# A change to a kernel

A Trainium2 kernel in Tile. Each change is traced through the code before it is run; then its result is given, and at the end why.

## The inputs

From the reference program:

~~~python
D_MODEL = 1024
BATCH = 1
SEQ = 512
DEPTH = 2
DEC_BATCH = 8
DEC_SEQ = 4
PAST_LEN = 1024
PAGE_SIZE = 128
N_HEADS_RET = 4
HD_RET = 128
D_RET = N_HEADS_RET * HD_RET
N_HEADS_ATT = 8
HD_ATT = 64
D_ATT = N_HEADS_ATT * HD_ATT
D_MIX = D_RET + D_ATT
D_IN = 4 * D_RET + 3 * D_ATT
SPLITS = (D_RET, 2 * D_RET, 3 * D_RET, 4 * D_RET, 4 * D_RET + D_ATT, 4 * D_RET + 2 * D_ATT)
DIL_PATTERNS = ((128, 1), (512, 4), (2048, 16))
WIN_MAX = 2048
RET_CHUNK = 128
D_FF = 2816
CONV_W = 3
ROPE_THETA = 10000.0
EPS = 1e-6
kernel_name = "hybrid_retention_dilated_attn_convffn_step"
_drawn_inputs = setup_inputs
def setup_inputs(seed: int = 0) -> dict:
    key = jax.random.key(seed)
    ks = jax.random.split(key, 20)
    f32 = jnp.float32
    nrm = lambda k, shape, scale: scale * jax.random.normal(k, shape, f32)
    w_ctx = min(WIN_MAX, PAST_LEN)
    return {
        "x_prompt": nrm(ks[0], (BATCH, SEQ, D_MODEL), 1.0),
        "x_sample": nrm(ks[1], (DEC_BATCH, DEC_SEQ, D_MODEL), 1.0),
        "cache_win_k": nrm(ks[2], (DEPTH, DEC_BATCH, w_ctx, N_HEADS_ATT, HD_ATT), 1.0),
        "cache_win_v": nrm(ks[3], (DEPTH, DEC_BATCH, w_ctx, N_HEADS_ATT, HD_ATT), 1.0),
        "state_ret": nrm(ks[4], (DEPTH, DEC_BATCH, N_HEADS_RET, HD_RET, HD_RET), 0.5),
        "state_conv": nrm(ks[5], (DEPTH, DEC_BATCH, CONV_W - 1, 2 * D_FF), 0.5),
        "norm1_w": 1.0 + nrm(ks[6], (DEPTH, D_MODEL), 0.02),
        "w_in": nrm(ks[7], (DEPTH, D_MODEL, D_IN), D_MODEL ** -0.5),
        "ret_gn_w": 1.0 + nrm(ks[8], (DEPTH, D_RET), 0.02),
        "w_out": nrm(ks[9], (DEPTH, D_MIX, D_MODEL), D_MIX ** -0.5),
        "norm2_w": 1.0 + nrm(ks[10], (DEPTH, D_MODEL), 0.02),
        "w_up": nrm(ks[11], (DEPTH, D_MODEL, 2 * D_FF), D_MODEL ** -0.5),
        "conv_w": nrm(ks[12], (DEPTH, CONV_W, 2 * D_FF), CONV_W ** -0.5),
        "conv_b": nrm(ks[13], (DEPTH, 2 * D_FF), 0.02),
        "w_down": nrm(ks[14], (DEPTH, D_FF, D_MODEL), D_FF ** -0.5),
        "final_norm_w": 1.0 + nrm(ks[15], (D_MODEL,), 0.02),
    }
def setup_inputs(seed=0):
    import zlib
    import numpy as np
    out = dict(_drawn_inputs(seed))
    spreads = {}
    factors = {'ret_gn_w': 4.656, 'final_norm_w': 8.177, 'conv_b': 4.267}
    for name, (base, spread) in spreads.items():
        noise = np.random.default_rng([zlib.crc32(name.encode()), seed]).standard_normal(out[name].shape)
        drawn = base * np.exp(spread * noise) if base else spread * noise
        out[name] = __import__('jax').numpy.asarray(drawn.astype(out[name].dtype))
    for name, factor in factors.items():
        out[name] = (out[name] * factor).astype(out[name].dtype)
    return out
~~~

## The kernel

This version passes the check below. Parts that the changes do not touch are left out, as marked.

~~~python
from contextlib import ExitStack
import numpy as np
import concourse.bass as bass
import concourse.tile as tile
from concourse import mybir
from concourse._compat import with_exitstack
F32 = mybir.dt.float32
F32R = mybir.dt.float32r
AF = mybir.ActivationFunctionType
OP = mybir.AluOpType
PSUM = bass.MemoryType.PSUM
DEPTH, D, SEQ, NB, T = 2, 1024, 512, 8, 4
PAST = 1024
NT = SEQ + NB * T
HC = NT // 2
PC = SEQ // 2
SC = NB * T // 2
KB = D // 128
ZB = 28
FB = 22
GROUPS = ((0, 5), (5, 10), (10, 14), (14, 18), (18, 22))
EPS = 1e-6
NEG = -1e30
BLK = 562
NBLK = 51
DECAY = [float(np.exp(np.float32(128.0) * np.log1p(-np.exp2(np.float32(-5.0 - h))))) for h in range(4)]
DECAY_S = [float(np.exp(np.float32(4.0) * np.log1p(-np.exp2(np.float32(-5.0 - h))))) for h in range(4)]
CONST = {}
_at = 0
for _n, _w in (("ident", 128), ("pbias", 512), ("sbias", 640), ("nbias", 64), ("dmask", 512), ("qdec", 512),
               ("kdec", 4), ("dmask_s", 128), ("kdec_s", 4), ("qdec_s", 16), ("own", 8)):
    CONST[_n] = (_at, _w)
    _at += _w
NCONST = _at
P_CONV, P_NORM, P_GN = 0, 352, 392
NPAR = 400
SEM = {"pe": 0.22, "act": 0.2, "dve": 0.14, "pool": 0.08, "sp": 0.1}
def need(kind, *aps, banks=0):
    return kind, aps, banks
def free_size(ap):
    n = 1
    for d in ap.shape[1:]:
        n *= d
    return n
class Clock:
    def __init__(self):
        self.now = dict.fromkeys(SEM, 0.0)
        self.dma = 0.0
        self.wrote, self.used = {}, {}
    @staticmethod
    def key(ap):
        return ap.tensor.name
    def when(self, eng, aps):
        t = 0.0
        for ap in aps:
            e, end = self.wrote.get(self.key(ap), (eng, 0.0))
            t = max(t, end if e == eng else end + SEM[eng])
        return t
    def issue(self, eng, outs, ins, cost):
        t = max(self.now[eng], self.when(eng, ins))
        for o in outs:
            for e, end in (self.wrote.get(self.key(o), (eng, 0.0)), self.used.get(self.key(o), (eng, 0.0))):
                if e != eng:
                    t = max(t, end + SEM[eng])
        end = t + cost
        self.now[eng] = end
        for i in ins:
            self.used[self.key(i)] = (eng, end)
        for o in outs:
            self.wrote[self.key(o)] = (eng, end)
class Engine:
    def __init__(self, clock, kind, eng):
        self.clock, self.kind, self.eng = clock, kind, eng
    def __getattr__(self, method):
        f = getattr(self.eng, method)
        def call(*args, **kw):
            aps = [a for a in args if isinstance(a, bass.AP)]
            named = {k: a for k, a in kw.items() if isinstance(a, bass.AP)}
            outs, ins = aps[:1], aps[1:] + [a for k, a in named.items() if k != "accum_out"]
            if "accum_out" in named:
                outs.append(named["accum_out"])
            if method == "tensor_tensor_reduce":
                outs.append(ins.pop())
            self.charge(method, outs, ins, args, kw)
            return f(*args, **kw)
# ... lines 86 to 112 left out
PACE = 0.4
URGENT = ("evac", "norm", "tail", "ffn", "feed")
class Stream:
    def __init__(self, clock, share):
        self.clock = clock
        self.credit = 0.0
        self.share = share
        self.gens = []
        self.banks = 4
        self.block = 0
    def spawn(self, gen, name, first=None):
        g = [gen, name, first or need("if", lambda: True)]
        if name == "norm":
            self.gens.insert(0, g)
        else:
            self.gens.append(g)
    def _run(self, g):
        t = self.clock.now["pe"]
        try:
            g[2] = next(g[0])
        except StopIteration:
            self.gens.remove(g)
        self.credit -= self.clock.now["pe"] - t
    def _ready(self, g, now):
        kind, aps, banks = g[2]
        if kind == "if":
            return aps[0]()
        if banks > self.banks:
            return False
        if kind == "pe":
            return self.clock.when(kind, aps) <= now
        idle = g[1] in URGENT or self.clock.now[kind] <= now + 0.6
        return idle and self.clock.when(kind, aps) <= now + 0.25
    def one(self, gated):
# ... lines 147 to 157 left out
        return piece is not None
    def pump(self, cost=0.0):
        self.credit = min(self.credit + self.share * cost, 4.0)
        while self.one(True):
            pass
    def before(self, aps):
        while self.clock.when("pe", aps) > self.clock.now["pe"] and self.one(False):
            pass
    def until(self, cond):
        while not cond():
            if not self.one(False):
                wait = [g for g in self.gens if g[2][0] != "if" and g[2][2] <= self.banks]
                self._run(min(wait, key=lambda g: self.clock.when(g[2][0], g[2][1])))
    def drain(self, name):
        self.until(lambda: not any(g[1].startswith(name) for g in self.gens))
@with_exitstack
def trunk(ctx: ExitStack, tc: tile.TileContext, xin, w_in, w_out, w_up, w_down, kc, vc, s0, sctx_d, params_d,
# ... lines 175 to 177 left out
    pe, act, dve, pool, sp = (Engine(clock, k, e) for k, e in (
        ("pe", nc.tensor), ("act", nc.scalar), ("dve", nc.vector), ("pool", nc.gpsimd), ("sp", nc.sync)))
    cpool = ctx.enter_context(tc.tile_pool(name="consts", bufs=1))
    wpool = ctx.enter_context(tc.tile_pool(name="weights", bufs=1))
    work = ctx.enter_context(tc.tile_pool(name="work", bufs=1))
    psum = ctx.enter_context(tc.tile_pool(name="psum", bufs=1, space=PSUM))
    ctx.enter_context(tc.manual_schedule())
    st = Stream(clock, 0.8)
    uid = [0]
    def name(s):
        uid[0] += 1
        return f"{s}_{uid[0]}"
    def blk(shape, dt=F32, s="b"):
        return work.tile(shape, dt, name=name(s), tag="blk", bufs=NBLK)
    def PE(*aps, banks=0):
        return need("pe", *aps, banks=banks)
    def EW(eng, *aps):
        return need(eng, *aps)
    def IF(f):
        return need("if", f)
    def store(dst, src):
        def gen():
            sp.dma_start(dst, src)
            return
            yield
        st.spawn(gen(), "store", EW("sp", src))
    rot = {}
    def rotate(t, tag, bufs):
        ends = rot.setdefault(tag, [])
        if len(ends) >= bufs:
            old = clock.key(ends[len(ends) - bufs])
            last = max(clock.used.get(old, ("pe", 0.0)), clock.wrote.get(old, ("pe", 0.0)), key=lambda v: v[1])
            clock.used[clock.key(t)] = last
        ends.append(t)
        return t
    def sec(shape):
        st.banks -= 1
        return psum.tile(shape, F32, name=name("sec"), tag="sec", bufs=4)
    def done(n=1):
        st.banks += n
    def small(shape, s, bufs):
        return work.tile(shape, F32, name=name(s), tag=s, bufs=bufs)
    main = []
    halves = []
    def add_block(src, nk, rhs, evac, pre=None):
        i = len(main)
        parts = [(0, nk)] if nk <= 4 else [(0, (nk + 1) // 2), ((nk + 1) // 2, nk)]
        main.append(dict(src=src, nk=nk, rhs=rhs, evac=evac, pre=pre, first=len(halves), parts=parts))
        for a, b in parts:
            halves.append((i, a, b))
    raw, split = {}, {}
    def load_w(s):
        if s < len(halves):
            i, a, b = halves[s]
            raw[s] = rotate(wpool.tile([128, b - a, 128], F32, name=name("raw"), tag="raw", bufs=6), "raw", 6)
            sp.dma_start(raw[s], main[i]["src"][:, a:b, :])
    def split_w(s):
        if s < len(halves):
            i, a, b = halves[s]
            if i >= len(main) - KB:
                hi, lo = (blk([128, b - a, 128], F32R, n) for n in ("wh", "wl"))
            else:
                hi, lo = (rotate(wpool.tile([128, b - a, 128], F32R, name=name(n), tag=n, bufs=5), n, 5)
                          for n in ("wh", "wl"))
            w = raw.pop(s)
            act.activation(hi, w, AF.Copy)
            dve.tensor_sub(lo, w, hi.bitcast(F32))
            split[s] = (hi, lo)
    x = [cpool.tile([128, 2, HC], F32, name=f"x{n}") for n in range(KB)]
    par = cpool.tile([128, NPAR], F32, name="par")
    ones = cpool.tile([128, 128], F32, name="ones")
    eps = cpool.tile([128, 1], F32, name="eps")
    cst = cpool.tile([128, NCONST], F32, name="cst")
    C = {n: cst[:, a:a + w] for n, (a, w) in CONST.items()}
    ident = C["ident"]
    def load_consts():
        sp.dma_start(cst, consts_d)
    evacs = []
    def main_bank():
        st.until(lambda: len(evacs) < 2)
        return rotate(psum.tile([128, 2, 512], F32, name=name("ps"), tag="main", bufs=2), "main", 2)
    class Norm:
        def __init__(self, idx):
            self.idx = idx
            self.h, self.l = [], []
            self.acc = self.rstd = None
        def weight(self, n):
            return par[:, P_NORM + self.idx * 8 + n:P_NORM + self.idx * 8 + n + 1]
        def feed(self, n):
            if n == 0:
                act.preload_act_table_set("natural_log_exp_and_others")
            sq = blk([128, 2, HC], F32, "sq")
            if n == KB - 1:
                act.activation(sq, x[n], AF.Square)
            w = self.weight(n)
            h = blk([128, 2, HC], F32R, "xh")
            l = blk([128, 2, HC], F32R, "xl")
            act.activation(h, x[n], AF.Copy, scale=w)
            dve.scalar_tensor_tensor(l, x[n], w, h.bitcast(F32), op0=OP.mult, op1=OP.subtract)
            self.h.append(h)
            self.l.append(l)
            if n < KB - 1:
                act.activation(sq, x[n], AF.Square)
            self.add(n, sq)
        def later(self, n):
            def gen():
                self.feed(n)
                return
                yield
            st.spawn(gen(), "feed", EW("act", x[n]))
        def ready(self, n=KB):
            st.until(lambda: len(self.h) >= n)
        def add(self, n, sq):
            if n == 0:
                self.acc = sq
            else:
                (dve if n == KB - 1 else pool).tensor_add(self.acc, self.acc, sq)
        def rsqrt(self, c, ps, r, v, t):
            act.activation(r[:, c], ps[:, :HC], AF.Ln, bias=eps, scale=1.0 / D)
            act.activation(r[:, c], r[:, c], AF.Exp, scale=-0.5)
            dve.tensor_scalar(v[:, c], ps[:, :HC], -0.5 / D, -0.5 * EPS, op0=OP.mult, op1=OP.add)
            yield EW("dve", r)
            dve.tensor_mul(t[:, c], r[:, c], r[:, c])
            yield EW("dve", t)
            dve.tensor_mul(t[:, c], t[:, c], v[:, c])
            yield EW("dve", t)
            dve.scalar_tensor_tensor(r[:, c], t[:, c], 1.5, r[:, c], op0=OP.add, op1=OP.mult)
        def finish(self):
            yield IF(lambda: len(self.h) == KB)
            yield PE(self.acc, banks=2)
            ps = [sec([128, 512]) for c in range(2)]
            for c in range(2):
                pe.matmul(ps[c][:, :HC], lhsT=ones, rhs=self.acc[:, c, :], start=True, stop=True)
            self.acc = None
            r, v, t = (blk([128, 2, HC], F32, s) for s in ("rstd", "var", "tmp"))
            for c in range(2):
                yield EW("act", ps[c])
                yield from self.rsqrt(c, ps[c], r, v, t)
                done()
            self.rstd = r
    class Last(Norm):
        def part(self, n, c, ps):
            if n == 0:
                if c == 0:
                    act.preload_act_table_set("natural_log_exp_and_others")
                self.parts, self.out, self.sq = 0, [], {}
            if n % 2 == 0:
                self.out.append(blk([128, 2, HC], F32, "yo"))
            xc, o = x[n][:, c], self.out[-1]
            dve.tensor_add(xc, xc, ps)
            st.spawn(self.square(n, c, xc, o), "feed", EW("act", xc))
            if n == KB - 1:
                st.spawn(self.tail(c, self.out), "tail")
        def square(self, n, c, xc, o):
            sq = blk([128, HC], F32, "sq")
            act.activation(sq, xc, AF.Square)
            act.activation(o[:, n % 2], xc, AF.Copy, scale=self.weight(n))
            if n == 0:
                self.acc = sq
            elif n < KB - 2:
                (dve if c else pool).tensor_add(self.acc, self.acc, sq)
            else:
                self.sq[n] = sq
            self.parts += 1
            return
            yield
        def tail(self, c, out):
            yield IF(lambda: self.parts >= KB - 2)
            yield PE(self.acc, banks=1)
            p = sec([128, 512])
            pe.matmul(p[:, :HC], lhsT=ones, rhs=self.acc, start=True, stop=False)
            for n in (KB - 2, KB - 1):
                yield IF(lambda: n in self.sq)
                yield PE(self.sq[n])
                pe.matmul(p[:, :HC], lhsT=ones, rhs=self.sq[n], start=False, stop=n == KB - 1)
            yield EW("act", p)
            r, v, t = (blk([128, 1, HC], F32, s) for s in ("rstd", "var", "tmp"))
            yield from self.rsqrt(0, p, r, v, t)
            done()
            for m in (0, 2, 1, 3):
                yield EW("dve", r)
                (pool if m == 1 or c == 0 else dve).tensor_mul(out[m], out[m], r.to_broadcast([128, 2, HC]))
                sp.dma_start(y_o[c, :, 2 * m:2 * m + 2], out[m])
    norms = [[Norm(0), Norm(2)], [Norm(1), Norm(3)], [Last(4)]]
    def rhs_of(norm):
        def get(k):
            norm.ready(k + 1)
            return norm.h[k], norm.l[k]
        return get
    def two(ap, w):
        return ap.rearrange("p (c n) -> p c n", c=2)
    def scaled_out(ps, rstd, dst):
        dve.tensor_mul(two(dst[:, 0:SEQ], PC), ps[:, :, 0:PC], rstd[:, :, 0:PC])
        dve.tensor_mul(two(dst[:, SEQ:NT], SC), ps[:, :, PC:HC], rstd[:, :, PC:HC])
    def rotary_out(ps, cos, sin, half, dst):
        a = blk([128, 2, HC], F32, "ra")
        b = blk([128, 2, HC], F32, "rb")
        dve.tensor_mul(a, ps[:, :, :HC], cos)
        for q in range(0, 128, 2 * half):
            lo, hi = slice(q, q + half), slice(q + half, q + 2 * half)
            dve.tensor_mul(b[lo], ps[hi, :, :HC], sin[hi])
            dve.tensor_mul(b[hi], ps[lo, :, :HC], sin[lo])
        pool.tensor_add(two(dst[:, 0:SEQ], PC), a[:, :, 0:PC], b[:, :, 0:PC])
        pool.tensor_add(two(dst[:, SEQ:NT], SC), a[:, :, PC:HC], b[:, :, PC:HC])
    def rsqrt_small(out, var, n):
        v = small([128, n], "rsv", 2)
        t = small([128, n], "rst", 2)
        act.activation(out, var, AF.Ln, bias=eps)
        act.activation(out, out, AF.Exp, scale=-0.5)
        dve.tensor_scalar(v, var, -0.5, -0.5 * EPS, op0=OP.mult, op1=OP.add)
        yield EW("dve", out)
        dve.tensor_mul(t, out, out)
        dve.tensor_mul(t, t, v)
        dve.scalar_tensor_tensor(out, t, 1.5, out, op0=OP.add, op1=OP.mult)
    def lazy(evac, norm):
        def start(ps):
            def gen():
                yield IF(lambda: norm.rstd is not None)
                yield EW("dve", ps, norm.rstd)
                evac(ps)
                evacs.pop(0)
            evacs.append(ps)
            st.spawn(gen(), "evac")
        return start
    class Layer:
        pass
    def rope_tables(L, l, first):
        def load():
            tabs = []
            for j in (first, first + 1):
                t = blk([128, 2, HC], F32, "rope")
                sp.dma_start(t, rope_d[:, j])
                tabs.append(t)
            L.tab[first] = tabs
        return load
    def fold_tables(L, first, norm):
        for t in L.tab[first]:
            pool.tensor_mul(t, t, norm.rstd)
    def att_pair(L, l, hp):
        q, k, v = L.qa[hp], L.ka[hp], L.va[hp]
        yield PE(v, banks=2)
        ps = sec([128, 4, 128])
# ... lines 420 to 425 left out
        vt = blk([128, 4, 128], F32, "vt")
        act.activation(vt, ps, AF.Copy)
        act.activation(L.vs[:, hp * 128:(hp + 1) * 128], ps2, AF.Copy)
        done(2)
        qs, ks = [], []
        kl = blk([128, SEQ], F32R, "kl")
        for s in range(2):
            r, o = slice(64 * s, 64 * s + 64), slice(64 - 64 * s, 128 - 64 * s)
            kk, qq = blk([128, SEQ], F32R, "kk"), blk([128, SEQ], F32R, "qq")
            yield EW("act", q, k)
            act.activation(qq[r], q[r, :SEQ], AF.Copy)
            act.activation(kk[r], k[r, :SEQ], AF.Copy)
            act.activation(kk[o], k[r, :SEQ], AF.Copy)
            yield EW("dve", qq, kk)
            dve.tensor_sub(qq[o], q[r, :SEQ], qq[r].bitcast(F32))
            dve.tensor_sub(kl[r], k[r, :SEQ], kk[r].bitcast(F32))
            qs.append(qq)
            ks.append(kk)
        del q, k
        L.qa[hp] = L.ka[hp] = None
        for i in range(4):
            yield from att_unit(L, hp, i, qs, ks, kl, vt)
    def att_unit(L, hp, i, qs, ks, kl, vt):
        n = (i + 1) * 128
        ps, pr, ms, pts = [], [], [], []
# ... lines 451 to 495 left out
    def pace(L):
        at = L.base + L.steps * PACE
        L.steps += 1
        return IF(lambda: st.block >= at)
# ... lines 500 to 534 left out
        yield PE(p, banks=2)
        ps = sec([128, 4, 128])
# ... lines 537 to 570 left out
        act.activation(o, po, AF.Copy, scale=m[:, 5:6])
        done()
        yield PE(o, banks=1)
        ps = sec([128, 4, 128])
# ... lines 575 to 582 left out
    def load_k(L, l, g, hp):
        L.kt[g, hp] = []
        for i in range(5):
            t = blk([128, 512], F32, "kt")
            sp.dma_start(t, kc[l, g, hp, i])
            L.kt[g, hp].append(t)
    def load_v(L, l, g, j):
        L.vt[g, j] = []
        for i in range(4):
            t = blk([128, 512], F32, "vt")
            sp.dma_start(t, vc[l, g, j, i])
            L.vt[g, j].append(t)
    def split_cat(L, k):
        h = blk([128, 2, HC], F32R, "ch")
        lo = blk([128, 2, HC], F32R, "cl")
        act.activation(h, L.cat[k], AF.Copy)
        dve.tensor_sub(lo, L.cat[k], h.bitcast(F32))
        L.cath[k] = (h, lo)
        L.cat[k] = None
# ... lines 602 to 609 left out
        yield PE(k, banks=1)
        ps = sec([128, 4, 128])
# ... lines 612 to 615 left out
        act.activation(kd, ps, AF.Copy, scale=C["kdec"][:, h:h + 1])
        done()
        yield PE(v, banks=1)
        ps = sec([128, 4, 128])
# ... lines 620 to 625 left out
        yield PE(k, q, banks=1)
        ps = sec([128, 4, 128])
# ... lines 628 to 634 left out
        yield PE(k, v, q, banks=1)
        ps = sec([32, 4, 128])
# ... lines 637 to 655 left out
        yield PE(kd, vt, banks=1)
        ps = sec([128, 4, 128])
# ... lines 658 to 666 left out
        yield PE(sm, qd, ss, banks=1)
# ... lines 668 to 673 left out
        on = blk([128, 4, 128], F32, "on")
# ... lines 675 to 689 left out
    def ret_gate(L, l, h, on):
        yield PE(on, banks=1)
        ps = sec([128, 4, 128])
        for c in range(4):
            pe.transpose(ps[:, c, :], on[:, c, :], ident)
        yield EW("dve", ps, L.sg[h])
        gw = par[:, P_GN + l * 4 + h:P_GN + l * 4 + h + 1]
        dve.scalar_tensor_tensor(L.cat[h][:, :, 0:PC], ps.rearrange("p (c a) n -> p c (a n)", c=2), gw,
                                 L.sg[h][:, :, 0:PC], op0=OP.mult, op1=OP.mult)
        done()
        L.have.add(("gate", h))
# ... lines 701 to 718 left out
        on = small([128, 128], "so", 1)
# ... lines 720 to 722 left out
        yield PE(on, banks=1)
        ps = sec([128, 128])
# ... lines 725 to 732 left out
    def ret_state(L, l):
        units = [(h, g) for h in range(4) for g in range(2)]
        bds = []
        for i in range(len(units) + 2):
            if i < len(units):
                h, g = units[i]
                bd = work.tile([96, 4, 128], F32R, name=name("bd"), tag="bd", bufs=3)
# ... lines 740 to 754 left out
    def mixer(l):
        L = Layer()
        norm = norms[l][0]
# ... lines 758 to 764 left out
        def begin():
            st.spawn(norm.finish(), "norm")
            rope_tables(L, l, 2)()
            L.qpad = work.tile([128, 4, NB, 32], F32, name=name("qpad"), tag="qpad", bufs=1)
# ... lines 769 to 772 left out
            def pairs(which):
                for hp in which:
                    yield IF(lambda: ("qa", hp) in L.have)
                    yield from att_pair(L, l, hp)
                L.have.add(("pairs", which))
# ... lines 778 to 791 left out
            def heads():
                for h in range(4):
                    yield IF(lambda: ("qr", h) in L.have)
                    yield from ret_head(L, l, h)
                yield IF(lambda: "ret_sample" in L.have)
                for h in range(4):
                    yield IF(lambda: ("gate", h) in L.have)
                    yield EW("act", L.cat[h])
                    split_cat(L, h)
# ... lines 801 to 804 left out
        def start_ret():
            L.qdp = work.tile([128, 4, NB, 32], F32, name=name("qdp"), tag="qpad2", bufs=1)
            pool.memset(L.qdp, 0.0)
            L.k3 = work.tile([96, 4, 128], F32R, name=name("k3"), tag="k3", bufs=1)
            L.v3 = work.tile([96, 4, 128], F32R, name=name("v3"), tag="v3", bufs=1)
            L.vss = small([32, 4, 128], "vss", 1)
            L.sts = small([32, 4, 32], "sts", 1)
        def va(hp):
            def evac(ps):
                if hp == 0:
                    fold_tables(L, 2, norm)
                L.va[hp] = blk([128, NT], F32, "va")
                scaled_out(ps, norm.rstd, L.va[hp])
                store(kv_o[l, 1, hp], L.va[hp])
            return evac
        def ka(hp):
            def evac(ps):
                L.ka[hp] = blk([128, NT], F32, "ka")
                rotary_out(ps, *L.tab[2], 32, L.ka[hp])
                pool.tensor_copy(L.ks[:, hp, :], L.ka[hp][:, SEQ:])
                store(kv_o[l, 0, hp], L.ka[hp])
            return evac
        def qa(hp):
            def evac(ps):
                L.qa[hp] = blk([128, NT], F32, "qa")
                rotary_out(ps, *L.tab[2], 32, L.qa[hp])
                for s in range(2):
                    r = slice(64 * s, 64 * s + 64)
                    c = (2 * hp + s) * T
                    pool.tensor_copy(L.qpad[r, hp, :, c:c + T],
                                     L.qa[hp][r, SEQ:].rearrange("p (b t) -> p b t", b=NB))
                L.cat[4 + hp] = blk([128, 2, HC], F32, "cat")
                L.have.add(("qa", hp))
                if hp == 2:
                    start_ret()
                if hp == 3:
                    L.tab.pop(2)
                    rope_tables(L, l, 0)()
                    fold_tables(L, 0, norm)
            return evac
        def g(h):
            def evac(ps):
                L.sg[h] = blk([128, 2, HC], F32, "sg")
                dve.tensor_mul(L.sg[h], ps[:, :, :HC], norm.rstd)
                if h == 3:
                    for i in range(4):
                        act.activation(L.sg[i], L.sg[i], AF.Silu)
                    act.preload_act_table_set("natural_log_exp_and_others")
                    L.have.add("sg")
            return evac
        def vr(h):
            def evac(ps):
                L.vr[h] = blk([128, NT], F32, "vr")
                scaled_out(ps, norm.rstd, L.vr[h])
            return evac
        def kr(h):
            def evac(ps):
                L.kr[h] = blk([128, NT], F32, "kr")
                rotary_out(ps, *L.tab[0], 64, L.kr[h])
            return evac
        def qr(h):
            def evac(ps):
                L.qr[h] = blk([128, NT], F32, "qr")
                rotary_out(ps, *L.tab[0], 64, L.qr[h])
                L.cat[h] = blk([128, 2, HC], F32, "catr")
                L.have.add(("qr", h))
                if h == 3:
                    L.tab.pop(0)
            return evac
        rhs = rhs_of(norm)
        order = []
        for hp in range(4):
            order += [(24 + hp, va(hp)), (20 + hp, ka(hp)), (16 + hp, qa(hp))]
        for h in range(4):
            order += [(8 + h, vr(h)), (4 + h, kr(h)), (h, qr(h))]
        for h in range(4):
            order.append((12 + h, g(h)))
        for n, (zb, evac) in enumerate(order):
            add_block(w_in[l, zb], KB, rhs, lazy(evac, norm), pre=begin if n == 0 else None)
        def pre_att():
            norm.h, norm.l = [], []
            st.drain(f"att{l}")
            for h in range(4):
                L.s0[h] = []
                for g in range(2):
                    t = blk([128, 4, 128], F32, "s0")
                    sp.dma_start(t, s0[l, h, :, g * 4:g * 4 + 4, :])
                    L.s0[h].append(t)
            L.have.add("s0")
            st.spawn(ret_state(L, l), f"rt{l}", IF(lambda: "ret" in L.have))
        def pre_ret():
            for k in range(4, 8):
                L.cath[k] = None
            st.drain(f"ret{l}")
            L.have.add("ret")
        n2 = norms[l][1]
        def add_att(n):
            return lambda ps: dve.tensor_add(x[n], x[n], ps[:, :, :HC])
        def add_ret(n):
            def evac(ps):
                dve.tensor_add(x[n], x[n], ps[:, :, :HC])
                n2.later(n)
            return evac
        for n in range(KB):
            add_block(w_out[l, n, :, 4:8, :], 4, lambda k: L.cath[4 + k], add_att(n),
                      pre=pre_att if n == 0 else None)
        for n in range(KB):
            add_block(w_out[l, n, :, 0:4, :], 4, lambda k: L.cath[k], add_ret(n), pre=pre_ret if n == 0 else None)
    def ffn(l):
        norm, nxt = norms[l][1], norms[l + 1][0]
        F = Layer()
        F.y, F.g = {}, {}
        rhs = rhs_of(norm)
        def begin():
            st.spawn(norm.finish(), "norm")
            F.ctx, F.last = [], []
            for s in range(2):
                t = blk([128, FB, NB, 2], F32, "ctx")
                sp.dma_start(t, sctx_d[l, :, s * FB:(s + 1) * FB])
                F.ctx.append(t)
                F.last.append(blk([128, FB, 18], F32, "last"))
        def conv(ps, s, j):
            yield IF(lambda: norm.rstd is not None)
            yield EW("dve", ps, norm.rstd)
            blkno = s * FB + j
            u = blk([128, BLK], F32, "u")
            us = u[:, 514:562].rearrange("p (b j) -> p b j", j=6)
            pool.memset(u[:, 0:2], 0.0)
            pool.tensor_copy(us[:, :, 0:2], F.ctx[s][:, j])
            dve.tensor_mul(two(u[:, 2:514], PC), ps[:, :, 0:PC], norm.rstd[:, :, 0:PC])
            dve.tensor_mul(u[:, 514:562].rearrange("p (c b j) -> p c b j", c=2, j=6)[:, :, :, 2:6],
                           ps[:, :, PC:HC].rearrange("p c (b t) -> p c b t", t=T),
                           norm.rstd[:, :, PC:HC].rearrange("p c (b t) -> p c b t", t=T))
            w = [par[:, P_CONV + (l * 44 + blkno) * 4 + j:P_CONV + (l * 44 + blkno) * 4 + j + 1] for j in range(4)]
            c = blk([128, BLK - 2], F32, "c")
            act.activation(c, u[:, 2:562], AF.Identity, bias=w[3], scale=w[2])
            pool.tensor_copy(F.last[s][:, j, 0:2], u[:, 512:514])
            pool.tensor_copy(F.last[s][:, j, 2:18].rearrange("p (b j) -> p b j", j=2), us[:, :, 4:6])
            evacs.pop(0)
            yield EW("dve", c)
            dve.scalar_tensor_tensor(c, u[:, 1:561], w[1], c, op0=OP.mult, op1=OP.add)
            dve.scalar_tensor_tensor(c, u[:, 0:560], w[0], c, op0=OP.mult, op1=OP.add)
            yield EW("act", c)
            if s == 0:
                act.activation(c, c, AF.Silu)
                F.g[j] = c
                return
            yield IF(lambda: j in F.g)
            g = F.g.pop(j)
            yield EW("pool", c, g)
            y = blk([128, 2, HC], F32, "y")
            pool.tensor_mul(y[:, :, 0:PC], two(g[:, 0:512], PC), two(c[:, 0:512], PC))
            tail = lambda t: t[:, 512:560].rearrange("p (c b j) -> p c b j", c=2, j=6)[:, :, :, 2:6]
            pool.tensor_mul(y[:, :, PC:HC].rearrange("p c (b t) -> p c b t", t=T), tail(g), tail(c))
            yield EW("act", y)
            h = blk([128, 2, HC], F32R, "yh")
            act.activation(h, y, AF.Copy)
            yield EW("dve", h)
            lo = blk([128, 2, HC], F32R, "yl")
# ... lines 964 to 969 left out
        def up(s, j):
            def evac(ps):
                evacs.append(ps)
                st.spawn(conv(ps, s, j), "ffn")
            return evac
        def down(n, last):
            def evac(ps):
                dve.tensor_add(x[n], x[n], ps[:, :, :HC])
                if last:
                    nxt.later(n)
            return evac
        def add_up(gi):
            for j in range(*GROUPS[gi]):
                add_block(w_up[l, j], KB, rhs, up(0, j), pre=begin if j == 0 else None)
                add_block(w_up[l, FB + j], KB, rhs, up(1, j))
        def add_down(gi):
            a, b = GROUPS[gi]
            last = gi == len(GROUPS) - 1
            def free():
                st.drain("ffn" if last else "none")
                for j in range(*GROUPS[gi - 1]):
                    F.y.pop(j)
            for n in range(KB):
                add_block(w_down[l, n, :, a:b, :], b - a, lambda k, a=a: F.y[a + k], down(n, last),
                          pre=free if n == 0 and gi else None)
        add_up(0)
        for gi in range(1, len(GROUPS)):
            add_up(gi)
            add_down(gi - 1)
        add_down(len(GROUPS) - 1)
    for l in range(DEPTH):
        mixer(l)
        ffn(l)
    sp.dma_start(par, params_d)
    dve.memset(ones, 1.0)
    dve.memset(eps, EPS)
    sp.dma_start(x[0], xin[:, 0])
    sp.dma_start(x[1], xin[:, 1])
    load_w(0)
    for n in range(2, KB):
        sp.dma_start(x[n], xin[:, n])
    for s in range(1, 6):
        load_w(s)
    load_consts()
    norms[0][0].feed(0)
    split_w(0)
    for n in range(1, 4):
        norms[0][0].feed(n)
    split_w(1)
    for n in range(4, KB):
        norms[0][0].feed(n)
    split_w(2)
    passes = ((0, 0), (0, 1), (1, 0))
    for i, b in enumerate(main[:-KB]):
        st.block = i
        if b["pre"]:
            b["pre"]()
        nk = b["nk"]
        ps = main_bank()
        parts = []
        for pi, (a, e) in enumerate(b["parts"]):
            s = b["first"] + pi
            parts.append((s, range(a, e)))
        for s, ks in parts:
            load_w(s + 6)
            split_w(s + 3)
            w = split.pop(s)
            for k in ks:
                r = b["rhs"](k)
                st.before([*w, *r])
                for j, (wi, ri) in enumerate(passes):
                    for c in range(2):
                        pe.matmul(ps[:, c, :HC], lhsT=w[wi][:, k - ks[0], :], rhs=r[ri][:, c, :],
                                  start=k == 0 and j == 0, stop=k == nk - 1 and j == 2)
                st.pump(0.7)
        b["evac"](ps)
        st.pump()
    main[-KB]["pre"]()
    for c in range(2):
        for n, b in enumerate(main[-KB:]):
            s, nk = b["first"], b["nk"]
            if c == 0:
                load_w(s + 6)
                split_w(s + 3)
            ps = main_bank()
            w = split[s]
            for k in range(nk):
                r = b["rhs"](k)
                st.before([*w, *r])
                for j, (wi, ri) in enumerate(passes):
                    pe.matmul(ps[:, 0, :HC], lhsT=w[wi][:, k, :], rhs=r[ri][:, c, :],
                              start=k == 0 and j == 0, stop=k == nk - 1 and j == 2)
                st.pump(0.35)
            norms[DEPTH][0].part(n, c, ps[:, 0, :HC])
            st.pump()
    st.drain("")
def _tables():
    f = np.float32
    lg = np.log1p(-np.exp2(f(-5.0) - np.arange(4, dtype=f))).astype(f)
    out = np.zeros((128, NCONST), f)
    def put(n, a):
        o, w = CONST[n]
        out[:a.shape[0], o:o + w] = a.reshape(a.shape[0], w)
    put("ident", np.eye(128, dtype=f))
    i, j = np.arange(128)[:, None], np.arange(128)[None, :]
    def bias(count):
        c = np.maximum(count, 1).astype(np.float64)
        return np.where(count > 0, 8.0 * np.log(c), NEG).astype(f)
    d = i - j
    four, sixteen = (d % 4 == 0).astype(int), (d % 16 == 0).astype(int)
    far = four + sixteen
    put("pbias", np.concatenate([bias(far), bias(far), bias((d <= 0) + far), bias((d >= 0) * (1 + far))], axis=1))
    t = np.arange(128)[:, None] % 4
    old = np.arange(128)
    pos = np.concatenate([512 + np.arange(512), (old // 4) * 16 + old % 4])[None, :]
    dist = PAST + t - pos
    count = (dist <= 128).astype(int) + ((dist % 4 == 0) & (dist <= 512)) + ((dist % 16 == 0) & (dist <= 2048))
    put("sbias", bias(count))
    nb = np.zeros((128, 2, NB * T), int)
    for g in range(2):
        for q in range(128):
            for tt in range(q % T + 1):
                nb[q, g, (4 * g + q // 32) * T + tt] = 1 + 2 * (tt == q % T)
    put("nbias", bias(nb))
    scale = f(128 ** -0.5)
    diff = (j - i).astype(f)
    dm = np.stack([np.where(diff >= 0, np.exp(np.maximum(diff, 0) * lg[h]), 0) * scale for h in range(4)], axis=1)
    put("dmask", dm.astype(f))
    put("qdec", np.broadcast_to(np.exp((np.arange(128, dtype=f) + 1)[None, None, :] * lg[None, :, None]),
                                (128, 4, 128)).astype(f))
    put("kdec", (np.exp((f(127) - np.arange(128, dtype=f))[:, None] * lg[None, :]) * scale).astype(f))
    a = np.arange(32)
    same = (a[:, None] // T) == (a[None, :] // T)
    ds = (a[None, :] - a[:, None]).astype(f)
    put("dmask_s", np.stack([np.where(same & (ds >= 0), np.exp(np.maximum(ds, 0) * lg[h]), 0) * scale
                             for h in range(4)], axis=1).astype(f))
    put("kdec_s", (np.exp((f(T - 1) - (a % T).astype(f))[:, None] * lg[None, :]) * scale).astype(f))
    put("qdec_s", np.broadcast_to(np.exp((np.arange(T, dtype=f) + 1)[None, None, :] * lg[None, :, None]),
                                  (128, 4, T)).astype(f))
    put("own", np.concatenate([a[:, None] // T == np.arange(NB)[None, :]] * 3).astype(f))
    rope = np.zeros((128, 4, 2, HC), f)
    p = np.arange(NT)
    p = np.where(p < SEQ, p, PAST + (p - SEQ) % T).astype(f)
    for first, half in ((0, 64), (2, 32)):
        e = (-np.arange(half, dtype=f) / f(half)).astype(f)
        inv = np.power(10000.0, e.astype(np.float64)).astype(f)
        ang = (p[None, :] * inv[:, None]).astype(f).astype(np.float64)
        cos, sin = _chunk(np.cos(ang).astype(f)), _chunk(np.sin(ang).astype(f))
        rope[:, first] = np.concatenate([cos] * (128 // half))
        rope[:, first + 1] = np.concatenate([sin, -sin] * (64 // half))
    return out, rope
def _chunk(a):
    p = a[..., :SEQ].reshape(a.shape[:-1] + (2, PC))
    s = a[..., SEQ:].reshape(a.shape[:-1] + (2, SC))
    return np.concatenate([p, s], axis=-1)
def _layout(i):
    g = {k: np.asarray(v) for k, v in i.items()}
    a = {}
    tok = np.concatenate([g["x_prompt"].reshape(SEQ, D), g["x_sample"].reshape(NB * T, D)])
    a["xin"] = _chunk(tok.T.reshape(KB, 128, NT).transpose(1, 0, 2))
    def w(n):
        m = g[n]
        return m.reshape(DEPTH, m.shape[1] // 128, 128, m.shape[2] // 128, 128).transpose(0, 3, 2, 1, 4)
    for n in ("w_in", "w_out", "w_up", "w_down"):
        a[n] = w(n)
    old = np.arange(128)
    old = (old // 4) * 16 + old % 4
    k, v = g["cache_win_k"], g["cache_win_v"]
    k = k.reshape(DEPTH, 2, 4, PAST, 4, 128).transpose(0, 1, 4, 2, 5, 3)
    ko = k[..., old].transpose(0, 1, 2, 4, 3, 5).reshape(DEPTH, 2, 4, 1, 128, 512)
    a["kc"] = np.concatenate([k[..., 512:], ko], axis=3)
    v = v.reshape(DEPTH, 2, 4, PAST, 512)
    vn = v[:, :, :, 512:].reshape(DEPTH, 2, 4, 4, 128, 512).transpose(0, 1, 3, 2, 4, 5)
    a["vc"] = np.concatenate([vn, v[:, :, None, :, old]], axis=2)
    a["s0"] = g["state_ret"].transpose(0, 2, 3, 1, 4)
    a["sctx"] = g["state_conv"].reshape(DEPTH, NB, 2, 2 * FB, 128).transpose(0, 4, 3, 1, 2)
    cw = np.concatenate([g["conv_w"], g["conv_b"][:, None]], axis=1).reshape(DEPTH, 4, 2 * FB, 128)
    norm = np.concatenate([g["norm1_w"], g["norm2_w"], g["final_norm_w"][None]]).reshape(5, KB, 128)
    gn = g["ret_gn_w"].reshape(DEPTH, 4, 128)
    a["params"] = np.concatenate([cw.transpose(3, 0, 2, 1).reshape(128, -1), norm.transpose(2, 0, 1).reshape(128, -1),
                                  gn.transpose(2, 0, 1).reshape(128, -1)], axis=1)
    a["consts"], a["rope"] = _tables()
    return {n: np.ascontiguousarray(v, dtype=np.float32) for n, v in a.items()}
_INS = ["xin", "w_in", "w_out", "w_up", "w_down", "kc", "vc", "s0", "sctx", "params", "consts", "rope"]
_OUTS = {"y_o": (2, 128, KB, HC), "kv_o": (DEPTH, 2, 4, 128, NT), "pret_o": (DEPTH, 4, 128, 128),
         "sret_o": (DEPTH, 4, 128, NB, 128), "conv_o": (DEPTH, 128, 2 * FB, 18)}
def kernel(**inputs):
    import concourse.bacc as bacc
    from concourse.bass_utils import run_bass_kernel_spmd as run
    arrays = _layout(inputs)
    nc = bacc.Bacc("TRN2", target_bir_lowering=False, num_devices=1)
    args = [nc.dram_tensor(n, arrays[n].shape, F32, kind="ExternalInput").ap() for n in _INS]
    args += [nc.dram_tensor(n, s, F32, kind="ExternalOutput").ap() for n, s in _OUTS.items()]
    with tile.TileContext(nc) as tc:
        trunk(tc, *args)
    r = run(nc, [{n: arrays[n] for n in _INS}], core_ids=[0]).results[0]
    y, kv, pret, sret, conv = (np.asarray(r[n]) for n in _OUTS)
    y = y.transpose(1, 2, 0, 3)
    y = np.concatenate([y[..., :PC].reshape(128, KB, SEQ), y[..., PC:].reshape(128, KB, NB * T)], axis=-1)
    y = y.transpose(2, 1, 0).reshape(NT, D)
    kv = kv.transpose(0, 1, 4, 2, 3).reshape(DEPTH, 2, NT, 8, 64)
    kvp, kvs = kv[:, :, :SEQ], kv[:, :, SEQ:].reshape(DEPTH, 2, NB, T, 8, 64)
    conv = conv.transpose(0, 3, 2, 1).reshape(DEPTH, 18, 2 * FB * 128)
    return (y[:SEQ].reshape(1, SEQ, D), y[SEQ:].reshape(NB, T, D), kvp[:, 0][:, None], kvp[:, 1][:, None],
            pret[:, None], conv[:, None, :2], kvs[:, 0], kvs[:, 1], sret.transpose(0, 3, 1, 2, 4),
            conv[:, 2:].reshape(DEPTH, NB, 2, 2 * FB * 128))
~~~

## The check

Each version is built for the chip and then run in the instruction-level simulator with its race detector on. The run must end, and the outputs must be finite and agree with the reference within bounds. A version can fail by a data race, a semaphore race, a deadlock, NaN or inf, wrong values, a read of memory that it has not written, or a refusal by the build. The simulator fills memory that was never written with NaN and refuses most reads of bytes that still belong to an earlier tile. Tile gives a tile its slot at its first write; tiles of one tag take their slots in the order in which the code first writes them, while other ready work may be reordered; a deadlock over slots is found when the kernel is built.

## Change 1, to the kernel above

~~~diff
--- before.py
+++ after.py
@@ -32,8 +32,10 @@
     CONST[_n] = (_at, _w)
     _at += _w
 NCONST = _at
-P_CONV, P_NORM, P_GN = 0, 352, 392
-NPAR = 400
+P_NORM, P_GN = 0, 40
+NPAR = 48
+NCONV = 352
+EARLY = 640
 SEM = {"pe": 0.22, "act": 0.2, "dve": 0.14, "pool": 0.08, "sp": 0.1}
 def need(kind, *aps, banks=0):
     return kind, aps, banks
@@ -245,13 +247,12 @@
             split[s] = (hi, lo)
     x = [cpool.tile([128, 2, HC], F32, name=f"x{n}") for n in range(KB)]
     par = cpool.tile([128, NPAR], F32, name="par")
+    taps = cpool.tile([128, NCONV], F32, name="taps")
     ones = cpool.tile([128, 128], F32, name="ones")
     eps = cpool.tile([128, 1], F32, name="eps")
-    cst = cpool.tile([128, NCONST], F32, name="cst")
-    C = {n: cst[:, a:a + w] for n, (a, w) in CONST.items()}
+    cst = [cpool.tile([128, n], F32, name="cst") for n in (EARLY, NCONST - EARLY)]
+    C = {n: cst[0][:, a:a + w] if a < EARLY else cst[1][:, a - EARLY:a - EARLY + w] for n, (a, w) in CONST.items()}
     ident = C["ident"]
-    def load_consts():
-        sp.dma_start(cst, consts_d)
     evacs = []
     def main_bank():
         st.until(lambda: len(evacs) < 2)
@@ -263,12 +264,7 @@
             self.acc = self.rstd = None
         def weight(self, n):
             return par[:, P_NORM + self.idx * 8 + n:P_NORM + self.idx * 8 + n + 1]
-        def feed(self, n):
-            if n == 0:
-                act.preload_act_table_set("natural_log_exp_and_others")
-            sq = blk([128, 2, HC], F32, "sq")
-            if n == KB - 1:
-                act.activation(sq, x[n], AF.Square)
+        def scale(self, n):
             w = self.weight(n)
             h = blk([128, 2, HC], F32R, "xh")
             l = blk([128, 2, HC], F32R, "xl")
@@ -276,9 +272,27 @@
             dve.scalar_tensor_tensor(l, x[n], w, h.bitcast(F32), op0=OP.mult, op1=OP.subtract)
             self.h.append(h)
             self.l.append(l)
-            if n < KB - 1:
+        def feed(self, n):
+            if n == 0:
+                act.preload_act_table_set("natural_log_exp_and_others")
+            sq = blk([128, 2, HC], F32, "sq")
+            if n == KB - 1:
+                act.activation(sq, x[n], AF.Square)
+                self.scale(n)
+            else:
+                self.scale(n)
                 act.activation(sq, x[n], AF.Square)
             self.add(n, sq)
+        def square(self, n):
+            sq = blk([128, 2, HC], F32, "sq")
+            if n < 4:
+                pool.tensor_mul(sq, x[n], x[n])
+            else:
+                act.activation(sq, x[n], AF.Square)
+            if n == 0:
+                self.acc = sq
+            else:
+                (pool if n < 4 else dve).tensor_add(self.acc, self.acc, sq)
         def later(self, n):
             def gen():
                 self.feed(n)
@@ -389,9 +403,19 @@
         dve.tensor_mul(t, out, out)
         dve.tensor_mul(t, t, v)
         dve.scalar_tensor_tensor(out, t, 1.5, out, op0=OP.add, op1=OP.mult)
-    def lazy(evac, norm):
+    def lazy(evac, norm, copy=False):
         def start(ps):
-            def gen():
+            def gen(ps=ps):
+                if copy:
+                    raw_ps = blk([128, 2, HC], F32, "ev")
+                    yield EW("act", ps)
+                    act.activation(raw_ps, ps[:, :, :HC], AF.Copy)
+                    ps = raw_ps
+                    evacs.pop(0)
+                    yield IF(lambda: norm.rstd is not None)
+                    yield EW("dve", ps, norm.rstd)
+                    evac(ps)
+                    return
                 yield IF(lambda: norm.rstd is not None)
                 yield EW("dve", ps, norm.rstd)
                 evac(ps)
@@ -880,7 +904,7 @@
         for h in range(4):
             order.append((12 + h, g(h)))
         for n, (zb, evac) in enumerate(order):
-            add_block(w_in[l, zb], KB, rhs, lazy(evac, norm), pre=begin if n == 0 else None)
+            add_block(w_in[l, zb], KB, rhs, lazy(evac, norm, l == 0 and n == 0), pre=begin if n == 0 else None)
         def pre_att():
             norm.h, norm.l = [], []
             st.drain(f"att{l}")
@@ -935,7 +959,7 @@
             dve.tensor_mul(u[:, 514:562].rearrange("p (c b j) -> p c b j", c=2, j=6)[:, :, :, 2:6],
                            ps[:, :, PC:HC].rearrange("p c (b t) -> p c b t", t=T),
                            norm.rstd[:, :, PC:HC].rearrange("p c (b t) -> p c b t", t=T))
-            w = [par[:, P_CONV + (l * 44 + blkno) * 4 + j:P_CONV + (l * 44 + blkno) * 4 + j + 1] for j in range(4)]
+            w = [taps[:, (l * 44 + blkno) * 4 + j:(l * 44 + blkno) * 4 + j + 1] for j in range(4)]
             c = blk([128, BLK - 2], F32, "c")
             act.activation(c, u[:, 2:562], AF.Identity, bias=w[3], scale=w[2])
             pool.tensor_copy(F.last[s][:, j, 0:2], u[:, 512:514])
@@ -1000,47 +1024,70 @@
     for l in range(DEPTH):
         mixer(l)
         ffn(l)
-    sp.dma_start(par, params_d)
+    first = norms[0][0]
+    act.preload_act_table_set("natural_log_exp_and_others")
     dve.memset(ones, 1.0)
     dve.memset(eps, EPS)
-    sp.dma_start(x[0], xin[:, 0])
-    sp.dma_start(x[1], xin[:, 1])
-    load_w(0)
-    for n in range(2, KB):
-        sp.dma_start(x[n], xin[:, n])
-    for s in range(1, 6):
-        load_w(s)
-    load_consts()
-    norms[0][0].feed(0)
-    split_w(0)
-    for n in range(1, 4):
-        norms[0][0].feed(n)
-    split_w(1)
+    sp.dma_start(par, params_d[:, :NPAR])
+    start = (("x", 0), ("w", 0), ("x", 1), ("w", 2), ("x", 2), ("x", 3), ("w", 1), ("x", 4), ("w", 3), ("x", 5),
+             ("x", 6), ("x", 7))
+    for what, n in start:
+        if what == "x":
+            sp.dma_start(x[n], xin[:, n])
+        else:
+            load_w(n)
+    load_w(4)
+    load_w(5)
+    for what, n in start:
+        if what == "x":
+            first.scale(n)
+            if n < 4:
+                first.square(n)
+        else:
+            split_w(n)
     for n in range(4, KB):
-        norms[0][0].feed(n)
-    split_w(2)
+        first.square(n)
     passes = ((0, 0), (0, 1), (1, 0))
-    for i, b in enumerate(main[:-KB]):
-        st.block = i
+    def products(b, ps, k, w, k0):
+        r = b["rhs"](k)
+        st.before([*w, *r])
+        for j, (wi, ri) in enumerate(passes):
+            for c in range(2):
+                pe.matmul(ps[:, c, :HC], lhsT=w[wi][:, k - k0, :], rhs=r[ri][:, c, :],
+                          start=k == 0 and j == 0, stop=k == b["nk"] - 1 and j == 2)
+    main[0]["pre"]()
+    sp.dma_start(cst[0], consts_d[:, :EARLY])
+    ps = [main_bank() for _ in range(2)]
+    for k in range(KB):
+        if k == KB // 2:
+            load_w(6)
+            load_w(7)
+            split_w(4)
+        for n in range(2):
+            products(main[n], ps[n], k, split[2 * n + k // 4], k // 4 * 4)
+            st.pump(0.7)
+    load_w(8)
+    load_w(9)
+    split_w(5)
+    split_w(6)
+    sp.dma_start(cst[1], consts_d[:, EARLY:])
+    sp.dma_start(taps, params_d[:, NPAR:])
+    for n in range(2):
+        main[n]["evac"](ps[n])
+    del ps
+    st.pump()
+    for i, b in enumerate(main[2:-KB]):
+        st.block = i + 2
         if b["pre"]:
             b["pre"]()
-        nk = b["nk"]
         ps = main_bank()
-        parts = []
         for pi, (a, e) in enumerate(b["parts"]):
             s = b["first"] + pi
-            parts.append((s, range(a, e)))
-        for s, ks in parts:
             load_w(s + 6)
             split_w(s + 3)
             w = split.pop(s)
-            for k in ks:
-                r = b["rhs"](k)
-                st.before([*w, *r])
-                for j, (wi, ri) in enumerate(passes):
-                    for c in range(2):
-                        pe.matmul(ps[:, c, :HC], lhsT=w[wi][:, k - ks[0], :], rhs=r[ri][:, c, :],
-                                  start=k == 0 and j == 0, stop=k == nk - 1 and j == 2)
+            for k in range(a, e):
+                products(b, ps, k, w, a)
                 st.pump(0.7)
         b["evac"](ps)
         st.pump()
@@ -1146,8 +1193,8 @@
     cw = np.concatenate([g["conv_w"], g["conv_b"][:, None]], axis=1).reshape(DEPTH, 4, 2 * FB, 128)
     norm = np.concatenate([g["norm1_w"], g["norm2_w"], g["final_norm_w"][None]]).reshape(5, KB, 128)
     gn = g["ret_gn_w"].reshape(DEPTH, 4, 128)
-    a["params"] = np.concatenate([cw.transpose(3, 0, 2, 1).reshape(128, -1), norm.transpose(2, 0, 1).reshape(128, -1),
-                                  gn.transpose(2, 0, 1).reshape(128, -1)], axis=1)
+    a["params"] = np.concatenate([norm.transpose(2, 0, 1).reshape(128, -1), gn.transpose(2, 0, 1).reshape(128, -1),
+                                  cw.transpose(3, 0, 2, 1).reshape(128, -1)], axis=1)
     a["consts"], a["rope"] = _tables()
     return {n: np.ascontiguousarray(v, dtype=np.float32) for n, v in a.items()}
 _INS = ["xin", "w_in", "w_out", "w_up", "w_down", "kc", "vc", "s0", "sctx", "params", "consts", "rope"]
~~~

### Trace

1. Hunks in order.
   - Constants: `P_NORM, P_GN = 0, 40`, `NPAR = 48`, `NCONV = 352`, `EARLY = 640`; these are offsets into `par`, the widths of `par` and `taps`, and the split point of the constants.
   - Tiles: new `taps`; `cst` becomes a list of two tiles in `cpool`; `load_consts` is removed.
   - `Norm`: `feed` is split into `scale` and `feed`; new `square` (tag `blk`, Pool, ACT and DVE).
   - `lazy`: new `copy` flag, with a `blk` tile `ev` filled by ACT from PSUM tag `main`.
   - `w_in` blocks: the flag is set for layer 0, block 0.
   - `conv`: taps are read from `taps`.
   - Start-up: new load and split order (tags `raw` 6, `wh`/`wl` 5), two blocks interleaved over both `main` slots, late DMAs for `cst[0]`, `cst[1]` and `taps`.
   - `_layout`: `params` is reordered.

2. Parameter offsets. Norm fills 5*8 = 40 columns, gn 2*4 = 8, conv 2*44*4 = 352. So `P_GN = 40` is right, and `params_d[:, :NPAR]` is 48 wide. `params_d[:, NPAR:]` is 352 wide, matching `taps`. The `taps` index `(l * 44 + blkno) * 4 + j` reaches (44+43)*4+3 = 351, the last column. This closes on those widths.

3. Constant offsets. `ident` starts at 0 and `pbias` at 128, ending at 640. `sbias` starts at 640, so `a < EARLY` puts exactly the first two in `cst[0]`, and no table straddles the cut. `consts_d[:, :EARLY]` and `consts_d[:, EARLY:]` match the two widths.

4. Slots of the two constant tiles. The line is `cst = [cpool.tile([128, n], F32, name="cst") for n in (EARLY, NCONST - EARLY)]`, and the pool is `tc.tile_pool(name="consts", bufs=1)`. No tag is given, and both calls pass the same name. Question: do they get one slot or two? A tile without a tag or an offset takes its tag from its name, and tiles made in a loop under one name share `bufs` slots. The unchanged line for `x` agrees: eight tiles in a comprehension of the same pool carry distinct names `f"x{n}"`, and all eight are live at once. If the tag came from the assigned variable, those eight would share one slot. So both `cst` tiles have tag `cst`, and that tag has one slot.

5. Following the shared slot. First write of `cst[0]`: `sp.dma_start(cst[0], consts_d[:, :EARLY])`, after `main[0]["pre"]()`. First write of `cst[1]`: `sp.dma_start(cst[1], consts_d[:, EARLY:])`, after the eight k trips. The second must wait until `cst[0]` is released, which needs every access of `cst[0]` to be over. Its readers include `ident` in `ret_gate`: `pe.transpose(ps[:, c, :], on[:, c, :], ident)`. That runs in both layers, so the last reader is in layer 1.

6. Does that wait close into a cycle? After the `cst[1]` DMA, the same SP queue issues `taps` and then every `load_w(s + 6)` from s = 4 on, that is raw 10 upward. The schedule is manual, so these follow the stuck DMA on SP. Only weight halves up to 9 are loaded, which is blocks 0 to 4. `ret_gate` of head 0 needs `L.sg[0]`, which comes from block 24 of the layer's order, and so needs half 48. Its load is behind the `cst[1]` DMA, which waits for the release of `cst[0]`, which waits for that `ret_gate`. This is a cycle on any schedule, found when slots are assigned.

7. Could the release of `cst[0]` come earlier? `C` and `ident` keep views of it for the whole function, and the reads of `ident` are traced into layer 1's mixer. Nothing in the printed lines ends its life before the write of `cst[1]`. The cycle stands.

8. Raw ring. Loads run in the order 0, 2, 1, 3, 4, 5, filling six slots. Loads 6 and 7 at k = 4 reuse the slots of raw 0 and 2, already split; loads 8 and 9 reuse raw 1 and 3, also split. At i = 2, s = 4, load 10 reuses raw 4, split at k = 4. No block arises here.

9. Split ring. The first four splits are 0, 2, 1, 3, then 4 at k = 4; five slots are full. `split_w(5)` is the sixth and reuses the slot of half 0, whose matmuls at k = 0..3 have been emitted by then. `split` entries 0 to 3 are read by `split[2 * n + k // 4]` and never popped, where the old loop used `split.pop(s)`. If a release follows the dropped reference, as `del q, k` and `del ps` hint, this is a second block over slots; if it follows the last access, it is harmless. The printed lines do not settle it.

10. PSUM. `main_bank()` twice takes both `main` slots, and `evacs` is empty, so no wait arises. Each `[128, 2, 512]` fp32 tile is two banks and each `c` writes its own bank. `start=k == 0 and j == 0` is therefore the first write of its bank, and interleaving two blocks does not clear another group's written-bits, which the Trainium skill's page on PSUM makes bank-wide.

11. `copy` path. ACT reads PSUM and writes SBUF, which is legal; `ps = raw_ps` has shape `[128, 2, HC]`, so `ps[:, :, PC:HC]` in `scaled_out` stays in range. Question: can block 1's `ka` evacuation run before block 0's `va`, which does `fold_tables(L, 2, norm)`? Block 0 now has an extra ACT step, so it can fall behind if `norm.rstd` is already set; `one` is partly left out, so this stays open as a possible wrong-value path.

12. `square` and `scale`. Pool multiplies `x[n]` in SBUF, legal; `acc` is set at n = 0 and added for 1..7 in order. `h` holds eight entries before `begin` spawns `finish`. The table preload precedes the first ACT operation, and `par` is sent before the `x` tiles. These close.

13. Weighing. The fault of steps 4 to 6 needs no particular timing: two long-lived tiles with one name in a single-buffer pool, the second waiting on reads that come after its own queue position. The points of steps 9 and 11 are only possible. The forecast is that the build reports a deadlock over the `cst` slot; the remaining doubt is whether an explicit name really serves as the tag.

Verdict before the run: it deadlocks (chance of passing: 8 in 100).

### Result

The version deadlocked.

~~~text
DeadlockException: Deadlock detected!
Tile cst_82 (needed by I-317, InstDMACopy from kernel.py::87) is waiting for a slot of tag 'cst' (without tag= or offset=, a tile's tag is its name) of pool 'consts' (bufs=1); all of that tag's slots are held by cst_81.
If the tiles on a line above must be live at the same time, raise bufs= for their tag or give some of them another tag.
  line 1210, in kernel: with tile.TileContext(nc) as tc:
~~~

## Trying a fix

Steps 4 to 6 found this fault: the message's cst_81 is `cst[0]`, which holds the only slot of tag 'cst' in pool 'consts' (bufs=1), and cst_82 is `cst[1]`, whose late load I-317 needs that slot. The repair has to supply one slot for each, so each gets its own name.

~~~diff
--- before.py
+++ after.py
@@ -251,5 +251,5 @@
     ones = cpool.tile([128, 128], F32, name="ones")
     eps = cpool.tile([128, 1], F32, name="eps")
-    cst = [cpool.tile([128, n], F32, name="cst") for n in (EARLY, NCONST - EARLY)]
+    cst = [cpool.tile([128, n], F32, name=f"cst{i}") for i, n in enumerate((EARLY, NCONST - EARLY))]
     C = {n: cst[0][:, a:a + w] if a < EARLY else cst[1][:, a - EARLY:a - EARLY + w] for n, (a, w) in CONST.items()}
     ident = C["ident"]
~~~

The names `cst0` and `cst1` give two tags with one slot each, so the second load waits for no reader of the first. Together they take NCONST columns, as the old single tile did. The larger slot of the failing version held 1508 columns, so 640 columns, 2560 bytes per partition, come on top of it. The unpopped `split` entries of step 9 and the evacuation order of step 11 could still show. Chance of passing: 76 in 100.

The patched version passed the check.

The run confirms that separate names close the deadlock and that no second fault stood behind it; the patched version was not run on a chip. The patch cures the fault and keeps the whole change, for 2560 bytes per partition over the failing version. `bufs=2` with one tag would also do, with both slots at the larger size. The forecast's "held 1508 columns" is false: `NCONST - EARLY` is 2528 - 640 = 1888.

## Why change 1 failed

The rule that decides the case is in the message: without `tag=` or `offset=`, a tile's tag is its name; and a tag in a pool with `bufs=1` has one slot if its tiles pass no `bufs=` of their own. Two tiles of one pool that must both stay readable therefore need, without `offset=`, two tags, given by two names or by `tag=`, or a tag with two slots. Before the change there was a single `cst` tile, written once, so nothing competed for its slot.

On a chip. The build stops while the instructions are being ordered, so no program exists and nothing reaches a chip.

The trace in hindsight. Steps 4 to 6 decided it and hold. Step 8 misnames a trip: half 4 is handled where `i` is 0 and `st.block` is 2, not at i = 2; its finding on the raw ring is unaffected. The message settles step 13's doubt whether a name serves as the tag. The run settles step 9: entries 0 to 3 of `split` are still never popped in the patched version, and it passed, so the missing pop does not block. The ordering doubt of step 11 rested on the left-out part of `one`; its lines stand unchanged in the patched version, which met no fault there.

To carry over. When one long-lived tile is split into several in a comprehension, see which of them share a tag and how many slots that tag has. Where there are too few slots for all of them, find the last read of the earlier tile and check that it does not wait for the first write of the later one or for work queued behind that write.
